# Transformer trunk with stick-breaking attention, retention and mixture-of-experts layers

A Trainium2 kernel in Tile, and a series of changes to it. Each change is traced through the code, then its result is given.

The kernel runs four sublayers over 256 tokens of width 1024: stick-breaking attention, a mixture of 16 experts, retention, and a second mixture. Each `phase` opens a fresh SBUF pool and a fresh PSUM pool whose tags and buffer counts, apart from the `small` tiles, come from the tables STICK, RETEN, SPARSE and BANKS, beside the lasting pools `cp`, `wp` and `mp`. Most weights arrive through a ring of "w" and "wx" tiles loaded from the sync queue; TensorE multiplies most of them, ScalarE and VectorE empty PSUM, and `ada_part` pieces are slotted between projections by `fill`. `moe` gathers up to 64 tokens per expert by one-hot matmuls, two experts per step, and `spill` handles any overflow in a runtime `tc.If`. Order comes from tracked tile accesses and slot releases; the code writes no semaphores.

## The inputs

The reference program's inputs, by name, type and shape:

~~~text
x: float32 [1, 256, 1024]
c: float32 [1, 1024]
positions: int32 [1, 256]
ada_w: float32 [2, 2, 1024, 3072]
ada_b: float32 [2, 2, 3072]
ln_g: float32 [2, 2, 1024]
ln_b: float32 [2, 2, 1024]
sb_w_in: float32 [1, 1024, 3072]
sb_w_out: float32 [1, 1024, 1024]
ret_w_in: float32 [1, 1024, 6144]
ret_gn_g: float32 [1, 2048]
ret_w_out: float32 [1, 2048, 1024]
router_w: float32 [1024, 16]
router_b: float32 [16]
moe_w_gate: float32 [2, 16, 1024, 512]
moe_w_up: float32 [2, 16, 1024, 512]
moe_w_down: float32 [2, 16, 512, 1024]
~~~

## The kernel

This version passes the check below.

~~~python
import math
from contextlib import ExitStack
import numpy as np
import concourse.bass as bass
import concourse.tile as tile
from concourse import mybir
from concourse._compat import with_exitstack
F32 = mybir.dt.float32
F32R = mybir.dt.float32r
BF16 = mybir.dt.bfloat16
I32 = mybir.dt.int32
AF = mybir.ActivationFunctionType
OP = mybir.AluOpType
AX = mybir.AxisListType
PSUM = bass.MemoryType.PSUM
TCARGS = {"schedule_with_timeline_sim": True}
P = 128
D = 1024
S = 256
NB = S // P
NK = D // P
DEPTH = 2
RH = 8
NE = 16
NG = 4
CAP = 64
ALPHA = (2 * DEPTH) ** 0.25
EPS = 1e-5
RQK = 128
BIG = 1e30
SLOTS = 9
STICK = {"wp": (4, 1024), "opu": (2, 512), "hB": (2, 2048), "E": (2, 512), "aux": (1, 640), "sb": (5, 768),
         "k4": (4, 1024), "qz": (2, 2048), "hA": (2, 2048), "wx": (1, 2048)}
RETEN = {"wp": (4, 1024), "opu": (2, 512), "hA": (2, 2048), "E": (2, 512), "og": (2, 1024), "hB": (2, 2048),
         "sg": (2, 1024), "v": (2, 1024), "rat": (4, 384), "rq": (1, 1024), "rk": (1, 1024), "ro1": (3, 512),
         "ro2": (2, 512)}
SPARSE = {"xn": (2, 1024), "xg": (3, 1024), "t2": (6, 512), "oneh": (2, 256), "pc": (1, 256), "pt": (2, 256),
          "wx": (9, 2048)}
BANKS = {"STICK": {"ps": 3, "po": 1, "pz": 1, "px": 1}, "RETEN": {"ps": 4, "po": 2, "pz": 1}, "SPARSE": {"ps": 8}}
def _const_arrays():
    i = np.arange(P)
    eye = np.eye(P, dtype=np.float32)
    negtri = np.where(i[:, None] >= i[None, :], -1.0, 0.0).astype(np.float32)
    strict = (i[:, None] < i[None, :]).astype(np.float32)
    incl = (i[:, None] <= i[None, :]).astype(np.float32)
    iota = np.broadcast_to(np.arange(1, CAP + 1, dtype=np.float32), (P, CAP))
    w4 = np.broadcast_to(np.arange(NG, 0, -1, dtype=np.float32), (P, NG))
    low = np.broadcast_to((np.arange(4)[None, :] < np.arange(4)[:, None]).astype(np.float32).reshape(1, 16), (P, 16))
    lg = np.log(1.0 - np.exp2(-5.0 - np.arange(RH, dtype=np.float64)))
    gp = np.exp(i[:, None] * lg)
    gm = np.exp(-i[:, None] * lg) * RQK ** -0.5
    gmx = np.exp((P - i[:, None]) * lg) * RQK ** -0.5
    invf = 1.0 / (np.float32(10000.0) ** (np.arange(0, RQK, 2, dtype=np.float32) / np.float32(RQK)))
    invf = np.broadcast_to(invf.astype(np.float32), (P, RQK // 2))
    hide = np.where(strict > 0, 0.0, -BIG).astype(np.float32)
    causal = np.concatenate([hide, np.zeros((P, P), np.float32), hide], 1)
    parts = {"eye": eye, "ones": np.ones((P, P)), "strict": strict, "incl": incl, "iota": iota, "low": low, "w4": w4,
             "gp": gp, "gp2": gp * gp, "gm": gm, "gmx": gmx, "invf": invf,
             "negtri": negtri, "mones": -np.ones((P, P)), "causal": causal}
    off, o = {}, 0
    for n, a in parts.items():
        off[n] = (o, o + a.shape[1])
        o += a.shape[1]
    return np.ascontiguousarray(np.concatenate([np.asarray(a, np.float32) for a in parts.values()], 1)), off
_CONST, _OFF = _const_arrays()
_KEPT = _OFF["negtri"][0]
@with_exitstack
def tile_trunk(ctx, tc, x, c, positions, ada_w, ada_b, ln_g, ln_b, sb_w_in, sb_w_out, ret_w_in, ret_gn_g,
               ret_w_out, router_w, router_b, moe_w_gate, moe_w_up, moe_w_down, const, out, mark=None):
    nc = tc.nc
    V, A, T, G, SY = nc.vector, nc.scalar, nc.tensor, nc.gpsimd, nc.sync
    mark = mark or (lambda s: None)
    cp = ctx.enter_context(tc.tile_pool(name="cp", bufs=1))
    wp = ctx.enter_context(tc.tile_pool(name="wp", bufs=SLOTS))
    mp = ctx.enter_context(tc.tile_pool(name="mp", bufs=2))
    state = {"n": 0}
    def nm(s):
        state["n"] += 1
        return f"{s}{state['n']}"
    def ps(shape=(P, 512), tag="ps"):
        return state["psum"].tile(list(shape), F32, tag=tag, name=nm(tag), bufs=state["banks"][tag])
    TAGS = {"hh": "hA", "hl": "hA", "oh": "hB", "ol": "hB", "wh": "wp", "wl": "wp", "kT": "k4", "v4": "k4",
            "hm": "opu", "rows": "sb", "cpad": "sb", "hT": "xg", "sphT": "xg", "hidT": "t2", "mosg": "t2", "moy": "t2", "moyh": "t2", "moyl": "t2",
            "dy": "t2", "spu": "t2"}
    def phase(name):
        leave()
        state["bufs"], state["banks"], state["name"] = globals()[name], BANKS[name], name
        state["open"] = [tc.tile_pool(name=nm("ph"), bufs=1, reuse_waits="tile"),
                         tc.tile_pool(name=nm("pp"), bufs=1, space=PSUM, reuse_waits="tile")]
        state["cur"], state["psum"] = [p.__enter__() for p in state["open"]]
        state["ring"] = ["w"] * SLOTS + ["wx"] * state["bufs"].get("wx", (0, 0))[0]
        state["at"] = 0
        for tag, (bufs, n) in state["bufs"].items():
            for _ in range(bufs):
                state["cur"].tile([P, n], F32, tag=tag, name=nm("lay"), bufs=bufs)
    def leave():
        for p in reversed(state.get("open", [])):
            p.__exit__(None, None, None)
        state["open"] = []
    def big(shape, name, dt=F32):
        tag = TAGS.get(name, name)
        return state["cur"].tile(list(shape), dt, tag=tag, name=nm(name), bufs=state["bufs"][tag][0])
    def tmp(shape, tag, bufs=2, dt=F32):
        return mp.tile(list(shape), dt, tag=tag, name=nm(tag), bufs=bufs)
    def keep(shape, name, dt=F32):
        return cp.tile(list(shape), dt, tag=name, name=name)
    def load(src):
        tag = state["ring"][state["at"] % len(state["ring"])]
        state["at"] += 1
        if tag == "wx":
            t = big([P, 4, 512], "wx")
        else:
            t = wp.tile([P, 4, 512], F32, tag="w", name=nm("w"))
        SY.dma_start(t, src.rearrange("(k p) f -> p k f", p=P))
        return t
    phase("STICK")
    xrows = x[0].rearrange("(b p) d -> p b d", p=P)
    outrows = out[0].rearrange("(b p) d -> p b d", p=P)
    con = keep([P, _KEPT], "con")
    SY.dma_start(con[:, 0:2 * P], const[:, 0:2 * P])
    C = {n: con[:, a:b] for n, (a, b) in _OFF.items() if b <= _KEPT}
    ident, ones = C["eye"], C["ones"]
    crow = tmp([8, P], "crow", 1)
    SY.dma_start(crow, c[0].rearrange("(k p) -> k p", p=P))
    rows = big([P, 2, P], "rows")
    SY.dma_start(rows[0:96, 0, :], ada_b.rearrange("l s (k p) -> (l s k) p", p=P))
    colp = ps()
    T.transpose(colp[:, 0:8], crow, ident[0:8, 0:8])
    cact = keep([P, NK], "cact")
    A.activation(cact, colp[:, 0:8], AF.Silu)
    cpad = big([P, NK, 32], "cpad")
    G.memset(cpad, 0.0)
    V.tensor_copy(cpad[:, :, 0:1], cact.unsqueeze(2))
    posi = keep([P, NB], "posi", I32)
    wr = keep([P, NK, NE], "wr")
    rb = keep([P, NE], "rb")
    counts = keep([P, 2, P], "counts", BF16)
    col = keep([P, 176], "col")
    def vectors():
        SY.dma_start(rows[0:32, 1, :], ln_g.rearrange("l s (k p) -> (l s k) p", p=P))
        SY.dma_start(rows[32:64, 1, :], ln_b.rearrange("l s (k p) -> (l s k) p", p=P))
        SY.dma_start(rows[64:80, 1, :], ret_gn_g[0].rearrange("(k p) -> k p", p=P))
        cq = ps()
        T.transpose(cq[:, 0:96], rows[0:96, 0, :], ident[0:96, 0:96])
        T.transpose(cq[:, 96:176], rows[0:80, 1, :], ident[0:80, 0:80])
        V.tensor_copy(col, cq[:, 0:176])
        SY.dma_start(con[:, 2 * P:_KEPT], const[:, 2 * P:_KEPT])
        SY.dma_start(posi, positions[0].rearrange("(b p) -> p b", p=P))
        SY.dma_start(wr, router_w.rearrange("(k p) e -> p k e", p=P))
        SY.dma_start(rb, router_b.rearrange("(o e) -> o e", o=1).to_broadcast([P, NE]))
        V.tensor_copy(counts[:, 0, :], C["strict"])
        V.tensor_copy(counts[:, 1, :], ones)
    def gcol(i):
        return col[:, 96 + 8 * i:104 + 8 * i]
    def bcol(i):
        return col[:, 128 + 8 * i:136 + 8 * i]
    def row_ps(cols):
        pt = ps()
        for q in range(4):
            T.matmul(pt[:, q * P:(q + 1) * P], cols[:, q:q + 1].to_broadcast([P, P]), ident,
                     start=(q == 0), stop=(q == 3))
        return pt
    trig = keep([P, 3, NB, 64], "trig")
    def rotary_tables():
        posf = tmp([P, NB], "posf", 1)
        V.tensor_copy(posf, posi)
        ang, nrev, r = [tmp([P, 64], f"ang{q}", 1) for q in range(3)]
        for b in range(NB):
            V.tensor_scalar(ang, C["invf"], posf[:, b:b + 1], None, op0=OP.mult)
            for w, sh in ((0, 0.25), (2, 0.0)):
                V.tensor_scalar(nrev, ang, 1.0 / (2.0 * math.pi), sh, op0=OP.mult, op1=OP.add)
                V.tensor_scalar(nrev, nrev, 12582912.0, None, op0=OP.add)
                V.tensor_scalar(nrev, nrev, -12582912.0, None, op0=OP.add)
                c1, c2 = 6.25, 17.0 / 512.0
                c3 = 2.0 * math.pi - c1 - c2
                V.scalar_tensor_tensor(r, nrev, -c1, ang, op0=OP.mult, op1=OP.add)
                V.scalar_tensor_tensor(r, nrev, -c2, r, op0=OP.mult, op1=OP.add)
                V.scalar_tensor_tensor(r, nrev, -c3, r, op0=OP.mult, op1=OP.add)
                if sh:
                    V.tensor_scalar(r, r, math.pi / 2.0, None, op0=OP.add)
                V.tensor_scalar(r, r, 3.1415925, -3.1415925, op0=OP.min, op1=OP.max)
                A.activation(trig[:, w, b, :], r, AF.Sin)
            V.tensor_scalar(trig[:, 1, b, :], trig[:, 2, b, :], -1.0, None, op0=OP.mult)
    sums = {}
    def ada_part(i, j, on_pe):
        l, s = divmod(i, 2)
        if i not in sums:
            sums[i] = tmp([P, 24], "sums", 3)
        e = big([P, 512], "E")
        o = ps() if on_pe else None
        for kt in range(2):
            wt = load(ada_w[l, s, kt * 512:(kt + 1) * 512, j * 512:(j + 1) * 512])
            for kk in range(4):
                k = 4 * kt + kk
                if on_pe:
                    T.matmul(o[32 * kk:32 * kk + 32, :], cpad[:, k, :], wt[:, kk, :], start=(kt == 0), stop=(kt == 1))
                elif k == 0:
                    V.tensor_scalar(e, wt[:, kk, :], cact[:, 0:1], None, op0=OP.mult)
                else:
                    V.scalar_tensor_tensor(e, wt[:, kk, :], cact[:, k:k + 1], e, op0=OP.mult, op1=OP.add)
        if on_pe:
            A.activation(e, o, AF.Copy)
        def rest():
            tp = ps([P, 4, P], "po" if state["name"] == "RETEN" else "ps")
            for q in range(4):
                T.matmul(tp[:, q, :], e[:, q * P:(q + 1) * P], ones, start=(q == 0), stop=(q == 3))
            V.tensor_tensor(sums[i][:, 4 * j:4 * j + 4], tp[:, :, 0],
                            col[:, 24 * i + 4 * j:24 * i + 4 * j + 4], op=OP.add)
            if j >= 2:
                V.tensor_scalar(sums[i][:, 4 * j:4 * j + 4], sums[i][:, 4 * j:4 * j + 4], 1.0, None, op0=OP.add)
        return rest
    def ada_mod(i):
        m2 = sums[i]
        if i == 0:
            return m2[:, 8:16], m2[:, 0:8]
        mod = tmp([P, 16], "mod", 2)
        V.tensor_tensor(mod[:, 8:16], gcol(i - 1), m2[:, 8:16], op=OP.mult)
        V.tensor_tensor(mod[:, 0:8], bcol(i - 1), m2[:, 8:16], op=OP.mult)
        V.tensor_tensor(mod[:, 0:8], mod[:, 0:8], m2[:, 0:8], op=OP.add)
        return mod[:, 8:16], mod[:, 0:8]
    def gate_row(i):
        gate = tmp([P, D], "gate", 1)
        for j in range(2):
            A.activation(gate[:, j * 512:(j + 1) * 512], row_ps(sums[i][:, 16 + 4 * j:20 + 4 * j]), AF.Copy)
        return gate
    todo, late = [], []
    def plan(i, js, on_pe=False):
        todo.extend((i, j, on_pe) for j in js)
    def fill(n=1):
        for _ in range(n):
            while late:
                late.pop(0)()
            if todo:
                late.append(ada_part(*todo.pop(0)))
    def urgent():
        return tc.high_priority(offset=1500)
    def flush():
        while todo or late:
            fill()
    def split_to(hi, lo, src):
        A.activation(hi, src, AF.Copy)
        return V.tensor_tensor(lo, src, hi, op=OP.subtract).ins
    def pieces(src):
        wt = load(src)
        for h in range(2):
            wh = big([P, 2, 512], "wh", F32R)
            wl = big([P, 2, 512], "wl", F32R)
            split_to(wh, wl, wt[:, 2 * h:2 * h + 2, :])
            for kk in range(2):
                yield 2 * h + kk, wh[:, kk, :], wl[:, kk, :]
    def mm3(dst, lh, ll, rh, rl, start, stop):
        T.matmul(dst, lh, rh, start=start, stop=False)
        T.matmul(dst, lh, rl, start=False, stop=False)
        state["mm"] = T.matmul(dst, ll, rh, start=False, stop=stop).ins
    def dense_tok(hh, hl, w, j, skew=False):
        out_ps = [ps() for _ in range(NB)]
        for kt in range(2):
            work = [(4 * kt + kk, wh, wl, b)
                    for kk, wh, wl in pieces(w[kt * 512:(kt + 1) * 512, j * 512:(j + 1) * 512]) for b in range(NB)]
            if skew and kt == 1:
                work.sort(key=lambda t: (t[3], t[0]))
            for k, wh, wl, b in work:
                mm3(out_ps[b], hh[:, k, b * P:(b + 1) * P], hl[:, k, b * P:(b + 1) * P], wh, wl,
                    k == 0, k == NK - 1)
        return out_ps
    def dense_feat(hh, hl, w, j):
        out_ps = [ps([P, 2, S]) for _ in range(2)]
        for kt in range(2):
            for kk, wh, wl in pieces(w[kt * 512:(kt + 1) * 512, j * 512:(j + 1) * 512]):
                k = 4 * kt + kk
                for m in range(4):
                    mm3(out_ps[m // 2][:, m % 2, :], wh[:, m * P:(m + 1) * P], wl[:, m * P:(m + 1) * P],
                        hh[:, k, :], hl[:, k, :], k == 0 and m % 2 == 0, k == NK - 1 and m % 2 == 1)
        return [out_ps[m // 2][:, m % 2, :] for m in range(4)]
    def transposed(src, k2):
        tp = ps([P, 2, S])
        for q in range(2):
            k = 2 * k2 + q
            for b in range(NB):
                T.transpose(tp[:, q, b * P:(b + 1) * P], src[b][:, k * P:(k + 1) * P], ident)
        return tp
    def shaped(dst, src, sc, sh, k):
        if k % 2:
            V.tensor_scalar(dst, src, sc[:, k:k + 1], sh[:, k:k + 1], op0=OP.mult, op1=OP.add)
        else:
            A.activation(dst, src, AF.Identity, scale=sc[:, k:k + 1], bias=sh[:, k:k + 1])
    def modulated(src, sc, sh):
        hh = big([P, NK, S], "hh", F32R)
        hl = big([P, NK, S], "hl", F32R)
        for k2 in range(NK // 2):
            tp = transposed(src, k2)
            h = big([P, 2, S], "hm")
            for q in range(2):
                shaped(h[:, q, :], tp[:, q, :], sc, sh, 2 * k2 + q)
            last = split_to(hh[:, 2 * k2:2 * k2 + 2, :], hl[:, 2 * k2:2 * k2 + 2, :], h)
        return hh, hl, last
    power = keep([P, 4], "power")
    G.memset(power, -0.5)
    def rstd_of(var, n):
        s = tmp([P, n], f"rs{n}")
        v = tmp([P, n], f"rv{n}")
        V.tensor_scalar(v, var, EPS, None, op0=OP.add)
        G.tensor_tensor(s, v, power[:, 0:n], op=OP.pow)
        u = tmp([P, n], f"ru{n}")
        V.tensor_tensor(u, s, s, op=OP.mult)
        V.tensor_tensor(u, u, v, op=OP.mult)
        V.tensor_scalar(u, u, -0.5, 1.5, op0=OP.mult, op1=OP.add)
        V.tensor_tensor(s, s, u, op=OP.mult)
        return s
    res = keep([P, NB, D], "res")
    def stats_tiles():
        return [tmp([P, 2, 6], f"st{b}", 1) for b in range(NB)]
    def accumulate(b, j, add, st):
        js = slice(j * 512, (j + 1) * 512)
        V.tensor_tensor(res[:, b, js], res[:, b, js], add, op=OP.add)
        if st:
            V.bn_stats(st[b][:, j, :], res[:, b, js])
    def moments(st, b):
        mv = tmp([P, 2], "mv")
        V.bn_aggr(mv, st[b])
        return mv[:, 0:1], rstd_of(mv[:, 1:2], 1)
    def norm(i, kind, st):
        mark(f"ln{i}")
        phase(kind)
        xn = []
        for b in range(NB):
            m, r = moments(st, b)
            t = big([P, D], "xn" if kind == "SPARSE" else "v")
            last = V.tensor_scalar(t, res[:, b, :], m, r, op0=OP.subtract, op1=OP.mult)
            xn.append(t)
        return xn, last.ins
    def affine(i, xn):
        for j in range(2):
            js = slice(j * 512, (j + 1) * 512)
            g, o = row_ps(gcol(i)[:, 4 * j:4 * j + 4]), row_ps(bcol(i)[:, 4 * j:4 * j + 4])
            for b in range(NB):
                V.scalar_tensor_tensor(res[:, b, js], xn[b][:, js], ALPHA, g, op0=OP.mult, op1=OP.mult)
                V.scalar_tensor_tensor(res[:, b, js], o, ALPHA, res[:, b, js], op0=OP.mult, op1=OP.add)
    def out_proj(oh, ol, w, gate, j, st):
        js = slice(j * 512, (j + 1) * 512)
        for b, pt in enumerate(dense_tok(oh, ol, w, j, skew=bool(st) and j == 1)):
            u = big([P, 512], "opu")
            V.tensor_tensor(u, pt, gate[:, js], op=OP.mult)
            accumulate(b, j, u, st)
    def stick_in(hh, hl, half, fill):
        w = sb_w_in[0]
        qz = big([P, 8, S], "qz")
        G.memset(qz, 0.0)
        kT = big([P, 4, S], "kT")
        v = big([P, NB, 512], "v4")
        for m, t in enumerate(dense_feat(hh, hl, w, half)):
            A.activation(qz[0:64, 2 * m, :], t[0:64, :], AF.Copy, scale=0.125)
            A.activation(qz[64:128, 2 * m + 1, :], t[64:128, :], AF.Copy, scale=0.125)
        fill()
        for m, t in enumerate(dense_feat(hh, hl, w, 2 + half)):
            V.tensor_copy(kT[:, m, :], t)
        fill()
        for b, t in enumerate(dense_tok(hh, hl, w, 4 + half)):
            V.tensor_copy(v[:, b, :], t)
        fill()
        return qz, kT, v
    def stick_attn(oh, ol, aux, qz, kT, v, half):
        negtri, mones, causal = aux[:, 0:P], aux[:, P:2 * P], aux[:, 2 * P:5 * P]
        if half == 0:
            tc.keep_in_program_order(A.preload_act_table_set("natural_log_exp_and_others"))
        for m in range(4):
            z = ps([P, 2, 512], "pz")
            for q in range(2):
                T.matmul(z[:, q, 0:256], kT[:, m, 0:P], qz[:, 2 * m + q, :], start=True, stop=False)
                T.matmul(z[:, q, 256:384], kT[:, m, P:S], qz[:, 2 * m + q, P:S], start=False, stop=True)
            a = big([P, 2, 384], "sb")
            V.tensor_tensor(a, z[:, :, 0:384], causal.unsqueeze(1).to_broadcast([P, 2, 384]), op=OP.add)
            e = big([P, 2, 384], "sb")
            A.activation(e, a, AF.Abs)
            A.activation(e, e, AF.Exp, scale=-1.0)
            A.activation(e, e, AF.Ln, bias=1.0)
            V.scalar_tensor_tensor(e, a, 0.0, e, op0=OP.max, op1=OP.add)
            sx = ps([P, 2, 512], "px")
            for q in range(2):
                T.matmul(sx[:, q, 0:384], negtri, e[:, q, :], start=True, stop=False)
                T.matmul(sx[:, q, P:2 * P], mones, e[:, q, 256:384], start=False, stop=True)
            V.tensor_tensor(a, a, sx[:, :, 0:384], op=OP.add)
            A.activation(a, a, AF.Exp)
            o = ps([P, S], "po")
            for q in range(2):
                hc = (2 * m + q) * 64
                T.matmul(o[64 * q:64 * q + 64, :], v[:, 0, hc:hc + 64], a[:, q, 0:256], start=True, stop=False)
                T.matmul(o[64 * q:64 * q + 64, P:S], v[:, 1, hc:hc + 64], a[:, q, 256:384], start=False, stop=True)
            k = 4 * half + m
            split_to(oh[:, k, :], ol[:, k, :], o)
    def rotated(pts):
        ts = []
        for b, pt in enumerate(pts):
            t1 = big([P, 8, 64], "ro1")
            t2 = big([P, 4, 2, 64], "ro2")
            V.tensor_tensor(t1, pt.rearrange("p (h d) -> p h d", d=64),
                            trig[:, 0, b, :].unsqueeze(1).to_broadcast([P, 8, 64]), op=OP.mult)
            p4 = pt.rearrange("p (h u d) -> p h u d", u=2, d=64)
            for u in range(2):
                V.tensor_tensor(t2[:, :, u, :], p4[:, :, 1 - u, :],
                                trig[:, 1 + u, b, :].unsqueeze(1).to_broadcast([P, 4, 64]), op=OP.mult)
            V.tensor_tensor(t1, t1, t2.rearrange("p h u d -> p (h u) d"), op=OP.add)
            ts.append(t1)
        return ts
    def ret_transposes(name, ts):
        dst = big([P, 4, S], name)
        for b, t in enumerate(ts):
            tp = ps([P, 4, P], "po")
            for h in range(4):
                T.transpose(tp[:, h, :], t.rearrange("p (h u) d -> p h (u d)", u=2)[:, h, :], ident)
            A.activation(dst[:, :, b * P:(b + 1) * P], tp, AF.Copy)
        return dst
    def ret_scores(qT, kT, at, half, hp):
        mask = C["incl"].unsqueeze(1).to_broadcast([P, 2, P])
        z2 = ps([P, 2, 512], "pz")
        for u in range(2):
            h = 2 * hp + u
            gh = 4 * half + h
            z = z2[:, u, :]
            T.matmul(z[:, 0:256], kT[:, h, 0:P], qT[:, h, :], start=True, stop=True)
            T.matmul(z[:, 256:384], kT[:, h, P:S], qT[:, h, P:S], start=True, stop=True)
            t = big([P, 384], "rat")
            zd = z.rearrange("p (u n) -> p u n", n=P)[:, 0:3:2, :]
            td = t.rearrange("p (u n) -> p u n", n=P)[:, 0:3:2, :]
            V.scalar_tensor_tensor(td, zd, C["gm"][:, gh:gh + 1], mask, op0=OP.mult, op1=OP.mult)
            A.activation(t[:, P:2 * P], z[:, P:2 * P], AF.Copy, scale=C["gmx"][:, gh:gh + 1])
            at.append(t)
    def ret_values(at, v, half, b):
        o = ps([P, 4, 256], "pz")
        st = tmp([P, 4, 6], "rst")
        mv = tmp([P, 4, 2], "rmv")
        for h in range(4):
            oh = o[:, h, :]
            vh = [v[h // 2][:, mb, (h % 2) * 256:(h % 2) * 256 + 256] for mb in range(NB)]
            if b == 0:
                T.matmul(oh, at[h][:, 0:P], vh[0], start=True, stop=True)
            else:
                T.matmul(oh, at[h][:, P:2 * P], vh[0], start=True, stop=False)
                T.matmul(oh, at[h][:, 2 * P:3 * P], vh[1], start=False, stop=True)
        for h in range(4):
            V.bn_stats(st[:, h, :], o[:, h, :])
        for h in range(4):
            V.bn_aggr(mv[:, h, :], st[:, h, :])
        vv = tmp([P, 4], "rvv")
        V.tensor_tensor(vv, mv[:, :, 1], C["gp2"][:, 4 * half:4 * half + 4], op=OP.mult)
        r = rstd_of(vv, 4)
        V.tensor_tensor(r, r, C["gp"][:, 4 * half:4 * half + 4], op=OP.mult)
        return o, mv, r
    def ret_gated(o, mv, r, sg, b):
        og = big([P, D], "og")
        for h in range(4):
            s = sg[h // 2][:, b, (h % 2) * 256:(h % 2) * 256 + 256]
            A.activation(s, s, AF.Copy, scale=r[:, h:h + 1])
            V.scalar_tensor_tensor(og[:, h * 256:(h + 1) * 256], o[:, h, :], mv[:, h, 0:1], s,
                                   op0=OP.subtract, op1=OP.mult)
        return og
    def ret_joined(og, half):
        oh = big([P, NK, S], "hh" if half else "oh", F32R)
        ol = big([P, NK, S], "hl" if half else "ol", F32R)
        for k2 in range(NK // 2):
            tp = ps([P, 2, S], "po")
            for q in range(2):
                k = 2 * k2 + q
                for b in range(NB):
                    T.transpose(tp[:, q, b * P:(b + 1) * P], og[b][:, k * P:(k + 1) * P], ident)
            for q in range(2):
                k = 2 * k2 + q
                g = col[:, 160 + 8 * half + k:161 + 8 * half + k]
                A.activation(oh[:, k, :], tp[:, q, :], AF.Copy, scale=g)
                V.scalar_tensor_tensor(ol[:, k, :], tp[:, q, :], g, oh[:, k, :], op0=OP.mult, op1=OP.subtract)
        return oh, ol
    def ret_out(oo, half, gate, j, st):
        out_proj(*oo, ret_w_out[0, half * D:(half + 1) * D, :], gate, j, st)
    def retention(xn, hh, hl, st, last, done):
        w = ret_w_in[0]
        oo, held = [], None
        for half in range(2):
            mark(f"ret{half}")
            with tc.issue_after(last):
                qs = rotated(dense_tok(hh, hl, w, half))
                if half == 0:
                    affine(1, xn)
                else:
                    og.append(ret_gated(*ret_values(at, v, 0, 1), sg, 1))
            with tc.issue_after(done):
                fill()
            ks = rotated(dense_tok(hh, hl, w, 2 + half))
            qT = ret_transposes("rq", qs)
            if half == 1:
                oo.append(ret_joined(og, 0))
            fill()
            v, sg, at, og = [], [], [], []
            for u in range(2):
                t = big([P, NB, 512], "v")
                for b, pt in enumerate(dense_tok(hh, hl, w, 4 + 2 * half + u)):
                    A.activation(t[:, b, :], pt, AF.Copy)
                v.append(t)
                if u == 0:
                    kT = ret_transposes("rk", ks)
                else:
                    ret_scores(qT, kT, at, half, 0)
                    ret_scores(qT, kT, at, half, 1)
                fill()
            for u in range(2):
                t = big([P, NB, 512], "sg")
                for b, pt in enumerate(dense_tok(hh, hl, w, 8 + 2 * half + u)):
                    A.activation(t[:, b, :], pt, AF.Silu)
                sg.append(t)
                if u == 0:
                    first = ret_values(at, v, half, 0)
                else:
                    og.append(ret_gated(*first, sg, 0))
                fill()
        mark("rout")
        gate = gate_row(2)
        with tc.issue_after(state["mm"]):
            og.append(ret_gated(*ret_values(at, v, 1, 1), sg, 1))
            ret_out(oo[0], 0, gate, 0, None)
            fill()
            ret_out(oo[0], 0, gate, 1, None)
            oo.append(ret_joined(og, 1))
            flush()
        for j in range(2):
            ret_out(oo[1], 1, gate, j, st)
    def small(shape, tag, dt=F32):
        return state["cur"].tile(list(shape), dt, tag=tag, name=nm(tag), bufs=1)
    def routing(lp):
        BG = NB * NG
        Lb = small([P, NB, NE], "L")
        V.tensor_tensor(Lb, lp[:, :, 0:NE], rb.unsqueeze(1).to_broadcast([P, NB, NE]), op=OP.add)
        L = Lb.rearrange("p b (g f) -> p (b g) f", f=4)
        Le = L.unsqueeze(3).to_broadcast([P, BG, 4, 4])
        Lj = L.unsqueeze(2).to_broadcast([P, BG, 4, 4])
        def flat(a):
            return a.rearrange("p b g -> p (b g)")
        def by4(a):
            return flat(a).unsqueeze(2).to_broadcast([P, BG, 4])
        def bc(a):
            return a.to_broadcast([P, NB, NG])
        gm = small([P, NB, NG], "gm")
        V.tensor_reduce(flat(gm), L, axis=AX.X, op=OP.max)
        ex = small([P, BG, 4], "ex")
        V.tensor_tensor(ex, L, by4(gm), op=OP.subtract)
        A.activation(ex, ex, AF.Exp)
        mx = small([P, NB, 1], "mx")
        V.tensor_reduce(mx, gm, axis=AX.X, op=OP.max)
        gd = small([P, NB, NG], "gd")
        V.tensor_tensor(gd, gm, bc(mx), op=OP.subtract)
        A.activation(gd, gd, AF.Exp)
        gt = small([P, BG, 4, 4], "rgt")
        V.tensor_tensor(gt, Lj, Le, op=OP.is_gt)
        eq = small([P, BG, 4, 4], "req")
        V.tensor_tensor(eq, Lj, Le, op=OP.is_equal)
        eqf = eq.rearrange("p g e j -> p g (e j)")
        V.tensor_tensor(eqf, eqf, C["low"].unsqueeze(1).to_broadcast([P, BG, 16]), op=OP.mult)
        V.tensor_tensor(gt, gt, eq, op=OP.add)
        top2 = small([P, BG, 4], "top2")
        V.tensor_reduce(top2, gt, axis=AX.X, op=OP.add)
        V.tensor_scalar(top2, top2, 2.0, None, op0=OP.is_lt)
        V.tensor_tensor(ex, ex, top2, op=OP.mult)
        sm = small([P, NB, NG], "sm")
        V.tensor_reduce(flat(sm), ex, axis=AX.X, op=OP.add)
        score = small([P, NB, NG], "score")
        V.tensor_tensor(score, gd, sm, op=OP.mult)
        top = small([P, NB, 1], "top")
        V.tensor_reduce(top, score, axis=AX.X, op=OP.max)
        fe = small([P, NB, NG], "fe")
        V.tensor_tensor(fe, score, bc(top), op=OP.is_equal)
        V.tensor_tensor(fe, fe, C["w4"].unsqueeze(1).to_broadcast([P, NB, NG]), op=OP.mult)
        V.tensor_reduce(top, fe, axis=AX.X, op=OP.max)
        selg = small([P, NB, NG], "selg")
        V.tensor_tensor(selg, fe, bc(top), op=OP.is_equal)
        sel = small([P, NB, NE], "sel", BF16)
        V.tensor_tensor(sel.rearrange("p b (g f) -> p (b g) f", f=4), top2, by4(selg), op=OP.mult)
        cnt = ps([P, NB, NE])
        T.matmul(cnt.rearrange("p b e -> p (b e)"), counts[:, 0, :], sel.rearrange("p b e -> p (b e)"),
                 start=True, stop=False)
        T.matmul(cnt[:, 1, :], counts[:, 1, :], sel[:, 0, :], start=False, stop=True)
        pos = small([P, NB, NE], "pos")
        V.scalar_tensor_tensor(pos, cnt, 1.0, sel, op0=OP.add, op1=OP.mult)
        def rest():
            V.reciprocal(sm, sm)
            V.tensor_tensor(ex, ex, by4(sm), op=OP.mult)
            comb = small([P, NB, NE], "comb")
            V.tensor_tensor(comb.rearrange("p b (g f) -> p (b g) f", f=4), ex, by4(selg), op=OP.mult)
            tot = ps([P, NE])
            for b in range(NB):
                T.matmul(tot, counts[:, 1, :], sel[:, b, :], start=(b == 0), stop=(b == NB - 1))
            most = small([P, 1], "most")
            V.tensor_reduce(most, tot, axis=AX.X, op=OP.max)
            flag = small([P, 1], "flag", I32)
            V.tensor_scalar(flag, most, float(CAP), None, op0=OP.is_gt)
            over = small([P, NB, NE], "over")
            V.scalar_tensor_tensor(over, pos, float(CAP), comb, op0=OP.is_gt, op1=OP.mult)
            return comb, over, flag
        return pos, rest
    def spill(l, xn, sc, sh, over, flag, gate):
        fv = nc.values_load(flag[0:1, 0:1], skip_runtime_bounds_check_because="only compared with zero")
        with tc.If(fv > 0):
            for b in range(NB):
                hT = big([P, NK, P], "sphT")
                for k2 in range(NK // 2):
                    tp = ps([P, 2, P])
                    for q in range(2):
                        k = 2 * k2 + q
                        T.transpose(tp[:, q, :], xn[b][:, k * P:(k + 1) * P], ident)
                        shaped(hT[:, k, :], tp[:, q, :], sc, sh, k)
                with tc.For_i(0, NE, 1) as e:
                    def dyn(w, r0, c0):
                        t = big([P, 1, 512], "dy")
                        G.dma_start(t, w[l, bass.ds(e, 1), r0:r0 + P, c0:c0 + 512].rearrange(
                            "e (k p) f -> p (e k) f", p=P))
                        return t
                    def up(w):
                        o = ps()
                        for k in range(NK):
                            t = dyn(w, P * k, 0)
                            T.matmul(o, hT[:, k, :], t[:, 0, :], start=(k == 0), stop=(k == NK - 1))
                        return o
                    pg = up(moe_w_gate)
                    pu = up(moe_w_up)
                    s = big([P, 512], "mosg")
                    A.activation(s, pg, AF.Silu)
                    V.tensor_tensor(s, s, pu, op=OP.mult)
                    tp = ps([P, 4, P])
                    for f in range(4):
                        T.transpose(tp[:, f, :], s[:, f * P:(f + 1) * P], ident)
                    hidT = big([P, 4, P], "hidT")
                    V.tensor_copy(hidT, tp)
                    for j in range(2):
                        po = ps()
                        for f in range(4):
                            t = dyn(moe_w_down, P * f, j * 512)
                            T.matmul(po, hidT[:, f, :], t[:, 0, :], start=(f == 0), stop=(f == 3))
                        u = big([P, 512], "spu")
                        V.scalar_tensor_tensor(u, po, over[:, b, 0:1], gate[:, j * 512:(j + 1) * 512],
                                               op0=OP.mult, op1=OP.mult)
                        accumulate(b, j, u, None)
                    nxt = small([P, NE], "nxt")
                    V.tensor_copy(nxt[:, 0:NE - 1], over[:, b, 1:NE])
                    V.tensor_copy(nxt[:, NE - 1:NE], over[:, b, 0:1])
                    V.tensor_copy(over[:, b, :], nxt)
    def moe(l, i, xn, sc, sh, st, after):
        with urgent():
            hT = [big([P, 4, S], "hT") for _ in range(2)]
            lp = ps([P, NB, P])
            for k2 in range(NK // 2):
                tp = transposed(xn, k2)
                for q in range(2):
                    k = 2 * k2 + q
                    shaped(hT[k // 4][:, k % 4, :], tp[:, q, :], sc, sh, k)
                    for b in range(NB):
                        T.matmul(lp[:, b, :].rearrange("p (r e) -> p r e", e=NE),
                                 hT[k // 4][:, k % 4, b * P:(b + 1) * P],
                                 wr[:, k, :].unsqueeze(1).to_broadcast([P, P // NE, NE]),
                                 start=(k == 0 and b == 0), stop=(k == NK - 1 and b == NB - 1))
            pos, rest = routing(lp)
        def gather(p, between):
            oneh = big([P, NB, 2, CAP], "oneh")
            V.tensor_tensor(oneh, pos[:, :, 2 * p:2 * p + 2].unsqueeze(3).to_broadcast([P, NB, 2, CAP]),
                            C["iota"].unsqueeze(1).unsqueeze(1).to_broadcast([P, NB, 2, CAP]), op=OP.is_equal)
            xg = big([P, NK, P], "xg")
            for kt in range(2):
                gp = ps([P, 4, P])
                for kk in range(4):
                    k = 4 * kt + kk
                    for b in range(NB):
                        T.matmul(gp[:, kk, :], xn[b][:, k * P:(k + 1) * P], oneh[:, b].rearrange("p e s -> p (e s)"),
                                 start=(kk == 0 and b == 0), stop=(kk == 3 and b == NB - 1))
                for kk in range(4):
                    shaped(xg[:, 4 * kt + kk, :], gp[:, kk, :], sc, sh, 4 * kt + kk)
                if kt == 0:
                    between()
            return oneh, xg
        def spread(p, oneh):
            pc = big([P, NB, 2, CAP], "pc")
            V.tensor_tensor(pc, oneh, comb[:, :, 2 * p:2 * p + 2].unsqueeze(3).to_broadcast([P, NB, 2, CAP]),
                            op=OP.mult)
            tpc = ps([P, NB, P])
            for b in range(NB):
                T.transpose(tpc[:, b, :], pc[:, b].rearrange("p e s -> p (e s)"), ident)
            cs = tmp([P, 1], "cs")
            V.tensor_reduce(cs, tpc, axis=AX.XY, op=OP.add)
            pt = big([P, NB, P], "pt", F32R)
            V.tensor_scalar(pt, tpc, 0.0, None, op0=OP.is_gt)
            return pt, cs
        mark(f"m{i}g")
        with urgent():
            nxt = gather(0, lambda: None)
        comb, over, flag = rest()
        held = []
        for p in range(NE // 2):
            mark(f"m{i}p{p}")
            oneh, xg = nxt
            last = p == NE // 2 - 1
            def up(w):
                o = ps()
                for kt in range(2):
                    ts = [load(w[l, 2 * p + u, 512 * kt:512 * kt + 512, :]) for u in range(2)]
                    for kk in range(4):
                        k = 4 * kt + kk
                        for u in range(2):
                            T.matmul(o[64 * u:64 * u + 64, :], xg[:, k, u * CAP:(u + 1) * CAP],
                                     ts[u][:, kk, :], start=(k == 0), stop=(k == NK - 1))
                return o
            pg = up(moe_w_gate)
            while held:
                held.pop(0)()
            sgt = big([P, 512], "mosg")
            A.activation(sgt, pg, AF.Silu)
            if p == 0:
                gate = gate_row(i)
            pu = up(moe_w_up)
            if p == 0:
                affine(i - 1, xn)
            V.tensor_tensor(sgt, sgt, pu, op=OP.mult)
            pt, cs = spread(p, oneh)
            hidT = big([P, 4, P], "hidT")
            def turn():
                tph = ps([P, 4, P])
                for f in range(4):
                    T.transpose(tph[:, f, :], sgt[:, f * P:(f + 1) * P], ident)
                V.tensor_copy(hidT, tph)
            if last:
                turn()
            else:
                nxt = gather(p + 1, turn)
            for j in range(2):
                py = ps()
                ts = [load(moe_w_down[l, 2 * p + u, :, j * 512:(j + 1) * 512]) for u in range(2)]
                for f in range(4):
                    for u in range(2):
                        T.matmul(py[64 * u:64 * u + 64, :], hidT[:, f, u * CAP:(u + 1) * CAP], ts[u][:, f, :],
                                 start=(f == 0), stop=(f == 3))
                y = big([P, 512], "moy")
                V.scalar_tensor_tensor(y, py, cs, gate[:, j * 512:(j + 1) * 512], op0=OP.mult, op1=OP.mult)
                yh = big([P, 512], "moyh", F32R)
                yl = big([P, 512], "moyl", F32R)
                split_to(yh, yl, y)
                def scatter(j=j, yh=yh, yl=yl, pt=pt, s=st if last else None):
                    for b in range(NB):
                        so = ps()
                        T.matmul(so, pt[:, b, :], yh, start=True, stop=False)
                        T.matmul(so, pt[:, b, :], yl, start=False, stop=True)
                        accumulate(b, j, so, s)
                held.append(scatter)
                if j == 1:
                    held.pop(0)()
            if last or p == 1:
                while held:
                    held.pop(0)()
            if p == 1:
                spill(l, xn, sc, sh, over, flag, gate)
            after(p)
    mark("ada0")
    plan(0, range(4), on_pe=True)
    fill()
    vectors()
    fill(2)
    SY.dma_start(res, xrows)
    aux = big([P, 5 * P], "aux")
    fill()
    SY.dma_start(aux, const[:, _KEPT:])
    flush()
    sc, sh = ada_mod(0)
    mark("mod0")
    hh, hl, _ = modulated([res[:, b, :] for b in range(NB)], sc, sh)
    A.activation(res, res, AF.Copy, scale=ALPHA)
    plan(0, range(4, 6))
    plan(1, range(6))
    plan(2, range(4))
    oh = big([P, NK, S], "oh", F32R)
    ol = big([P, NK, S], "ol", F32R)
    for half in range(2):
        mark(f"sin{half}")
        qkv = stick_in(hh, hl, half, fill)
        mark(f"sat{half}")
        stick_attn(oh, ol, aux, *qkv, half)
    mark("sout")
    fill(2)
    gate = gate_row(0)
    st = stats_tiles()
    for j in range(2):
        out_proj(oh, ol, sb_w_out[0], gate, j, st)
        fill()
    flush()
    with urgent():
        xn, last = norm(0, "SPARSE", st)
        sc, sh = ada_mod(1)
    mark("moe1")
    st = stats_tiles()
    moe(0, 1, xn, sc, sh, st, lambda p: rotary_tables() if p == 4 else None)
    with urgent():
        xn, last = norm(1, "RETEN", st)
        sc, sh = ada_mod(2)
        mark("mod2")
        hh, hl, done = modulated(xn, sc, sh)
    plan(2, range(4, 6))
    plan(3, range(6))
    st = stats_tiles()
    retention(xn, hh, hl, st, last, done)
    with urgent():
        xn, last = norm(2, "SPARSE", st)
        sc, sh = ada_mod(3)
    mark("moe3")
    st = stats_tiles()
    moe(1, 3, xn, sc, sh, st, lambda p: None)
    mark("ln3")
    rows_ = []
    for cols in (gcol(3), bcol(3)):
        t = big([P, D], "xn")
        for j in range(2):
            A.activation(t[:, j * 512:(j + 1) * 512], row_ps(cols[:, 4 * j:4 * j + 4]), AF.Copy)
        rows_.append(t)
    for b in range(NB):
        m, r = moments(st, b)
        for j in range(2):
            js = slice(j * 512, (j + 1) * 512)
            y = res[:, b, js]
            V.scalar_tensor_tensor(y, y, m, rows_[0][:, js], op0=OP.subtract, op1=OP.mult)
            V.scalar_tensor_tensor(y, y, r, rows_[1][:, js], op0=OP.mult, op1=OP.add)
            SY.dma_start(outrows[:, b, js], y)
    leave()
_INS = ['x', 'c', 'positions', 'ada_w', 'ada_b', 'ln_g', 'ln_b', 'sb_w_in', 'sb_w_out', 'ret_w_in', 'ret_gn_g',
        'ret_w_out', 'router_w', 'router_b', 'moe_w_gate', 'moe_w_up', 'moe_w_down']
def kernel(**inputs):
    import concourse.bacc as bacc
    from concourse.bass_utils import run_bass_kernel_spmd
    nc = bacc.Bacc("TRN2", target_bir_lowering=False, num_devices=1)
    arrays, args = {}, []
    for name in _INS:
        arrays[f"in_{name}"] = np.ascontiguousarray(inputs[name])
    arrays["in_const"] = _CONST
    for name, a in arrays.items():
        args.append(nc.dram_tensor(name, a.shape, mybir.dt.from_np(a.dtype), kind="ExternalInput").ap())
    o = nc.dram_tensor("out_0_dram", (1, S, D), F32, kind="ExternalOutput").ap()
    with tile.TileContext(nc, **TCARGS) as tc:
        tile_trunk(tc, *args, o)
    r = run_bass_kernel_spmd(nc, [arrays], core_ids=[0])
    return r.results[0]["out_0_dram"]
~~~

## The check

Each version is built for the chip and then run in the instruction-level simulator with its race detector on. The run must end, and the outputs must be finite and agree with the reference within bounds. A version can fail by a data race (a PSUM bank conflict among them), a semaphore race, a deadlock, NaN or inf, wrong values, a read of memory that it has not written, or a refusal by the build. The simulator fills memory that was never written with NaN and refuses most reads of bytes that still belong to an earlier tile. Tile gives a tile its slot at its first write; tiles of one tag take their slots in the order in which the code first writes them, while other ready work may be reordered; a deadlock over slots is found when the kernel is built.

## Change 1, to the kernel above

~~~diff
--- before.py
+++ after.py
@@ -99,6 +99,7 @@
         state["open"] = []
     def big(shape, name, dt=F32):
         tag = TAGS.get(name, name)
+        tag = tag if tag in state["bufs"] else "t2"
         return state["cur"].tile(list(shape), dt, tag=tag, name=nm(name), bufs=state["bufs"][tag][0])
     def tmp(shape, tag, bufs=2, dt=F32):
         return mp.tile(list(shape), dt, tag=tag, name=nm(tag), bufs=bufs)
@@ -201,7 +202,7 @@
         if on_pe:
             A.activation(e, o, AF.Copy)
         def rest():
-            tp = ps([P, 4, P], "po" if state["name"] == "RETEN" else "ps")
+            tp = ps([P, 4, P], "ps" if state["name"] == "SPARSE" else "po")
             for q in range(4):
                 T.matmul(tp[:, q, :], e[:, q * P:(q + 1) * P], ones, start=(q == 0), stop=(q == 3))
             V.tensor_tensor(sums[i][:, 4 * j:4 * j + 4], tp[:, :, 0],
@@ -252,9 +253,9 @@
         T.matmul(dst, lh, rh, start=start, stop=False)
         T.matmul(dst, lh, rl, start=False, stop=False)
         state["mm"] = T.matmul(dst, ll, rh, start=False, stop=stop).ins
-    def dense_tok(hh, hl, w, j, skew=False):
-        out_ps = [ps() for _ in range(NB)]
-        for kt in range(2):
+    def dense_tok(hh, hl, w, j, skew=False, out_ps=None, kts=(0, 1)):
+        out_ps = out_ps or [ps() for _ in range(NB)]
+        for kt in kts:
             work = [(4 * kt + kk, wh, wl, b)
                     for kk, wh, wl in pieces(w[kt * 512:(kt + 1) * 512, j * 512:(j + 1) * 512]) for b in range(NB)]
             if skew and kt == 1:
@@ -263,9 +264,9 @@
                 mm3(out_ps[b], hh[:, k, b * P:(b + 1) * P], hl[:, k, b * P:(b + 1) * P], wh, wl,
                     k == 0, k == NK - 1)
         return out_ps
-    def dense_feat(hh, hl, w, j):
-        out_ps = [ps([P, 2, S]) for _ in range(2)]
-        for kt in range(2):
+    def dense_feat(hh, hl, w, j, out_ps=None, kts=(0, 1)):
+        out_ps = out_ps or [ps([P, 2, S]) for _ in range(2)]
+        for kt in kts:
             for kk, wh, wl in pieces(w[kt * 512:(kt + 1) * 512, j * 512:(j + 1) * 512]):
                 k = 4 * kt + kk
                 for m in range(4):
@@ -284,10 +285,9 @@
             V.tensor_scalar(dst, src, sc[:, k:k + 1], sh[:, k:k + 1], op0=OP.mult, op1=OP.add)
         else:
             A.activation(dst, src, AF.Identity, scale=sc[:, k:k + 1], bias=sh[:, k:k + 1])
-    def modulated(src, sc, sh):
-        hh = big([P, NK, S], "hh", F32R)
-        hl = big([P, NK, S], "hl", F32R)
-        for k2 in range(NK // 2):
+    def modulated(src, sc, sh, into=None, k2s=range(NK // 2)):
+        hh, hl = into or [big([P, NK, S], n, F32R) for n in ("hh", "hl")]
+        for k2 in k2s:
             tp = transposed(src, k2)
             h = big([P, 2, S], "hm")
             for q in range(2):
@@ -342,20 +342,22 @@
             u = big([P, 512], "opu")
             V.tensor_tensor(u, pt, gate[:, js], op=OP.mult)
             accumulate(b, j, u, st)
-    def stick_in(hh, hl, half, fill):
+    def stick_in(hh, hl, half, fill, begun=None):
         w = sb_w_in[0]
+        kts = (1,) if begun else (0, 1)
+        pq, pk, pv = begun or (None, None, None)
         qz = big([P, 8, S], "qz")
         G.memset(qz, 0.0)
         kT = big([P, 4, S], "kT")
         v = big([P, NB, 512], "v4")
-        for m, t in enumerate(dense_feat(hh, hl, w, half)):
+        for m, t in enumerate(dense_feat(hh, hl, w, half, pq, kts)):
             A.activation(qz[0:64, 2 * m, :], t[0:64, :], AF.Copy, scale=0.125)
             A.activation(qz[64:128, 2 * m + 1, :], t[64:128, :], AF.Copy, scale=0.125)
         fill()
-        for m, t in enumerate(dense_feat(hh, hl, w, 2 + half)):
+        for m, t in enumerate(dense_feat(hh, hl, w, 2 + half, pk, kts)):
             V.tensor_copy(kT[:, m, :], t)
         fill()
-        for b, t in enumerate(dense_tok(hh, hl, w, 4 + half)):
+        for b, t in enumerate(dense_tok(hh, hl, w, 4 + half, False, pv, kts)):
             V.tensor_copy(v[:, b, :], t)
         fill()
         return qz, kT, v
@@ -753,43 +755,58 @@
                 spill(l, xn, sc, sh, over, flag, gate)
             after(p)
     mark("ada0")
-    plan(0, range(4), on_pe=True)
-    fill()
+    ready = [ada_part(0, j, True) for j in (0, 2)]
+    SY.dma_start(res[:, :, 0:512], xrows[:, :, 0:512])
     vectors()
-    fill(2)
-    SY.dma_start(res, xrows)
-    aux = big([P, 5 * P], "aux")
-    fill()
-    SY.dma_start(aux, const[:, _KEPT:])
-    flush()
+    for f in ready:
+        f()
     sc, sh = ada_mod(0)
     mark("mod0")
-    hh, hl, _ = modulated([res[:, b, :] for b in range(NB)], sc, sh)
+    rx = [res[:, b, :] for b in range(NB)]
+    hh, hl, _ = modulated(rx, sc, sh, k2s=(0, 1))
+    pq = [ps([P, 2, S]) for _ in range(2)]
+    pk = ps([P, 2, 2, S], "pz")
+    pv = ps([P, 2, 512], "px")
+    begun = (pq, [pk[:, u] for u in range(2)], [pv[:, u] for u in range(2)])
+    dense_feat(hh, hl, sb_w_in[0], 0, begun[0], (0,))
+    dense_feat(hh, hl, sb_w_in[0], 2, begun[1], (0,))
+    dense_tok(hh, hl, sb_w_in[0], 4, False, begun[2], (0,))
+    ready = [ada_part(0, j, True) for j in (1, 3)]
+    SY.dma_start(res[:, :, 512:D], xrows[:, :, 512:D])
+    aux = big([P, 5 * P], "aux")
+    SY.dma_start(aux, const[:, _KEPT:])
+    for f in ready:
+        f()
+    with urgent():
+        modulated(rx, sc, sh, (hh, hl), (2, 3))
     A.activation(res, res, AF.Copy, scale=ALPHA)
     plan(0, range(4, 6))
     plan(1, range(6))
-    plan(2, range(4))
     oh = big([P, NK, S], "oh", F32R)
     ol = big([P, NK, S], "ol", F32R)
     for half in range(2):
         mark(f"sin{half}")
-        qkv = stick_in(hh, hl, half, fill)
+        qkv = stick_in(hh, hl, half, fill, None if half else begun)
         mark(f"sat{half}")
         stick_attn(oh, ol, aux, *qkv, half)
     mark("sout")
-    fill(2)
+    flush()
     gate = gate_row(0)
     st = stats_tiles()
     for j in range(2):
         out_proj(oh, ol, sb_w_out[0], gate, j, st)
-        fill()
-    flush()
     with urgent():
         xn, last = norm(0, "SPARSE", st)
         sc, sh = ada_mod(1)
     mark("moe1")
     st = stats_tiles()
-    moe(0, 1, xn, sc, sh, st, lambda p: rotary_tables() if p == 4 else None)
+    plan(2, range(4))
+    def between(p):
+        if p == 6:
+            rotary_tables()
+        elif p < 6:
+            fill()
+    moe(0, 1, xn, sc, sh, st, between)
     with urgent():
         xn, last = norm(1, "RETEN", st)
         sc, sh = ada_mod(2)
~~~

The opening of the STICK phase is reordered into half-width passes with projections begun early in `pq`, `pk` and `pv`, and some of `ada_part` moves into the first `moe`. Two things are to be checked: whether "t2" slots suffice for `moe` and `spill` while an `e` tile awaits `rest`, and whether the "ps" banks left beside `pq` serve the second `ada_part` pair and `modulated`.

After p = 0, `between` calls `fill()`, and `ada_part(2, 0, False)` writes `e = big([P, 512], "E")`. SPARSE lists no "E", so `e` takes one of six "t2" slots. Its readers, the four matmuls of `rest`, are called by the next `fill()`, in `after(p)` of p = 1, and `spill` is called before that line. One `tc.For_i` body asks for 24 "dy" tiles, one "mosg", one "hidT" and two "spu", 28 in all, so it uses all six slots. The `tc.If` is scheduled as one unit and needs those six free at its start; `e`, written earlier, leaves five. `rest` must first write `tp`, a "ps" tile that follows the body's "ps" tiles in code order. The block waits for `e`, `e` for `rest`, and `rest` for the block.

In STICK, `pq` keeps two of three "ps" buffers. The third passes from `o` to `o` at `A.activation(e, o, AF.Copy)`, then to each `tp` of `transposed`; `rest` uses "po". That place holds, but the circle in the first `moe` cannot be scheduled.

Verdict: it deadlocks.

Result: the version deadlocked.

~~~text
DeadlockException: Deadlock detected!
Tile wx531_2468 (needed by I-2469, InstDMACopy from kernel.py::115) is waiting for a slot of tag 'wx' of pool 'ph249' (bufs=9); all of that tag's slots are held by wx487_2284, wx489_2291, wx490_2293, wx491_2303, wx492_2305, wx495_2318, wx496_2320, wx497_2330, wx498_2332.
Tile pc540_2514 (needed by I-2515, InstTensorTensor from kernel.py::679) is waiting for a slot of tag 'pc' of pool 'ph249' (bufs=1); all of that tag's slots are held by pc499_2343.
Tile oneh586_2696 (needed by I-2697, InstTensorTensor from kernel.py::662) is waiting for a slot of tag 'oneh' of pool 'ph249' (bufs=2); all of that tag's slots are held by oneh504_2353, oneh545_2524.
[cut]
~~~

## Change 2, to the kernel above

~~~diff
--- before.py
+++ after.py
@@ -597,8 +597,8 @@
     def spill(l, xn, sc, sh, over, flag, gate):
         fv = nc.values_load(flag[0:1, 0:1], skip_runtime_bounds_check_because="only compared with zero")
         with tc.If(fv > 0):
+            hT = big([P, NK, P], "sphT")
             for b in range(NB):
-                hT = big([P, NK, P], "sphT")
                 for k2 in range(NK // 2):
                     tp = ps([P, 2, P])
                     for q in range(2):
~~~

In `spill`, the tile `hT` is created once before the loop over `b` instead of once per iteration. Two things are to be checked: whether the `shaped` writes to `hT` for the second `b` wait for the matmuls reading it in the first `tc.For_i`, and whether the single `sphT` tile gets an "xg" slot inside the `tc.If` while the `xg` of `gather(p + 1)` is live.

For b = 0, `shaped` writes `hT[:, k, :]` for k = 0 to 7, odd k on VectorE and even k on ScalarE. In each of 16 trips, `up(moe_w_gate)` and `up(moe_w_up)` read all eight slices on TensorE. For b = 1 the same eight slices are written again, after that `tc.For_i` in the code, and a second loop reads them. All these accesses are on one tracked tile, so each rewrite is a write after a recorded read and waits for the first loop's matmuls. The second loop's reads wait in turn for the eight rewrites. No matmul sees slices of both blocks.

"xg" has three slots. When `spill` is called at p = 1, `nxt = gather(p + 1, turn)` has written the `xg` of p = 2, which holds one. The `xg` of p = 1 was last read by the matmuls of `pu`, which need nothing from the `tc.If`, so its slot comes free. The block asks for one `sphT` of 8 × 128 = 1024 floats, the slot's size: one held plus one asked is two of three.

Verdict: it passes the check.

Result: the version passed the check.

## Change 3, to the kernel above

~~~diff
--- before.py
+++ after.py
@@ -99,6 +99,7 @@
         state["open"] = []
     def big(shape, name, dt=F32):
         tag = TAGS.get(name, name)
+        tag = tag if tag in state["bufs"] else "t2"
         return state["cur"].tile(list(shape), dt, tag=tag, name=nm(name), bufs=state["bufs"][tag][0])
     def tmp(shape, tag, bufs=2, dt=F32):
         return mp.tile(list(shape), dt, tag=tag, name=nm(tag), bufs=bufs)
@@ -201,7 +202,7 @@
         if on_pe:
             A.activation(e, o, AF.Copy)
         def rest():
-            tp = ps([P, 4, P], "po" if state["name"] == "RETEN" else "ps")
+            tp = ps([P, 4, P], "ps" if state["name"] == "SPARSE" else "po")
             for q in range(4):
                 T.matmul(tp[:, q, :], e[:, q * P:(q + 1) * P], ones, start=(q == 0), stop=(q == 3))
             V.tensor_tensor(sums[i][:, 4 * j:4 * j + 4], tp[:, :, 0],
~~~

`big` falls back to tag "t2" when a phase lacks the requested tag, and `rest` in `ada_part` takes its PSUM tile from "po" in STICK as well as RETEN. Two things are to be checked: whether the single "po" buffer in STICK is always freed between `rest` and the `o` tiles of `stick_attn`, and whether every existing `big` call still resolves to its former tag.

In STICK, `tp` of `rest` is 4 × 128 floats, 2 KiB, one whole PSUM bank by the Trainium skill's page "PSUM — Partial Sum Buffer"; `o` of `stick_attn` is 256 floats. "po" thus stays one bank, and the tags take 3 + 1 + 2 + 2 = 8. Four matmuls write `tp` from `e` and `ones`, and one `V.tensor_tensor` with `col` reads it; no attention result is an input. `o` is written by four matmuls and read by the two instructions of `split_to`; no later `rest` result is an input. `rest` is called from `fill` and `flush`, never inside `for m in range(4):` of `stick_attn`. The slot changes hands in code order, and each holder is released by readers that need nothing from a later holder.

Without the new line, `state["bufs"][tag][0]` raises a KeyError for a missing tag, and the kernel above builds, so every existing call names a listed tag. "E" stands in STICK and RETEN, the two phases that run `ada_part`, and "wx" is requested only where the ring contains it. In RETEN the new expression still selects "po".

Verdict: it passes the check.

Result: the version passed the check.

## Change 4, on top of change 2

~~~diff
--- before.py
+++ after.py
@@ -80,8 +80,8 @@
     def ps(shape=(P, 512), tag="ps"):
         return state["psum"].tile(list(shape), F32, tag=tag, name=nm(tag), bufs=state["banks"][tag])
     TAGS = {"hh": "hA", "hl": "hA", "oh": "hB", "ol": "hB", "wh": "wp", "wl": "wp", "kT": "k4", "v4": "k4",
-            "hm": "opu", "rows": "sb", "cpad": "sb", "hT": "xg", "sphT": "xg", "hidT": "t2", "mosg": "t2", "moy": "t2", "moyh": "t2", "moyl": "t2",
-            "dy": "t2", "spu": "t2"}
+            "hm": "opu", "rows": "sb", "cpad": "sb", "hT": "t2", "sphT": "xg", "hidT": "t2", "mosg": "t2", "moy": "t2", "moyh": "t2", "moyl": "t2",
+            "dy": "t2", "rank": "pc", "spu": "t2"}
     def phase(name):
         leave()
         state["bufs"], state["banks"], state["name"] = globals()[name], BANKS[name], name
@@ -547,9 +547,9 @@
         gd = small([P, NB, NG], "gd")
         V.tensor_tensor(gd, gm, bc(mx), op=OP.subtract)
         A.activation(gd, gd, AF.Exp)
-        gt = small([P, BG, 4, 4], "rgt")
+        pair = big([P, 2, BG, 4, 4], "rank")
+        gt, eq = pair[:, 0], pair[:, 1]
         V.tensor_tensor(gt, Lj, Le, op=OP.is_gt)
-        eq = small([P, BG, 4, 4], "req")
         V.tensor_tensor(eq, Lj, Le, op=OP.is_equal)
         eqf = eq.rearrange("p g e j -> p g (e j)")
         V.tensor_tensor(eqf, eqf, C["low"].unsqueeze(1).to_broadcast([P, BG, 16]), op=OP.mult)
@@ -642,16 +642,16 @@
                     V.tensor_copy(over[:, b, :], nxt)
     def moe(l, i, xn, sc, sh, st, after):
         with urgent():
-            hT = [big([P, 4, S], "hT") for _ in range(2)]
             lp = ps([P, NB, P])
             for k2 in range(NK // 2):
                 tp = transposed(xn, k2)
+                hT = big([P, 2, S], "hT")
                 for q in range(2):
                     k = 2 * k2 + q
-                    shaped(hT[k // 4][:, k % 4, :], tp[:, q, :], sc, sh, k)
+                    shaped(hT[:, q, :], tp[:, q, :], sc, sh, k)
                     for b in range(NB):
                         T.matmul(lp[:, b, :].rearrange("p (r e) -> p r e", e=NE),
-                                 hT[k // 4][:, k % 4, b * P:(b + 1) * P],
+                                 hT[:, q, b * P:(b + 1) * P],
                                  wr[:, k, :].unsqueeze(1).to_broadcast([P, P // NE, NE]),
                                  start=(k == 0 and b == 0), stop=(k == NK - 1 and b == NB - 1))
             pos, rest = routing(lp)
~~~

The router's `hT` becomes four smaller "t2" tiles, and `gt` and `eq` in `routing` become halves of one `pair` tile of tag "pc". Two things are to be checked: whether the last read of `pair` frees the only "pc" slot before `spread` writes `pc`, and whether each `hT` holds the two `k` slices its matmuls into `lp` read until they finish.

`pair` is 2 × 8 × 4 × 4 = 256 floats, the size of the one "pc" slot. VectorE writes its halves as `gt` and `eq`, adds `eq` into `gt`, and reads it last in `V.tensor_reduce(top2, gt, axis=AX.X, op=OP.add)`. Its inputs are `L` and `C["low"]`, so nothing in `spread` is needed to finish it. `pc` is first written in `spread`, later in the code, from `comb`, which comes from `ex` after its product with `top2`. The slot is therefore released before `pc` takes it.

Each `hT` is [P, 2, S], 512 floats, exactly a "t2" buffer. `shaped` fills `hT[:, 0, :]` and `hT[:, 1, :]` for k = 2·k2 and 2·k2 + 1, and four matmuls, two per `q`, read those slices with `wr[:, k, :]` into `lp`. Four `hT` tiles on six slots never displace one another. A later "mosg" or "moy" takes the slot of an `hT` only once that tile's matmuls have finished, and those matmuls need only `xn`, `sc`, `sh`, `wr` and `ident`. The sums in `lp` keep all eight k.

Verdict: it passes the check.

Result: the version passed the check.

## Change 5, on top of change 4

~~~diff
--- before.py
+++ after.py
@@ -34,8 +34,8 @@
 RETEN = {"wp": (4, 1024), "opu": (2, 512), "hA": (2, 2048), "E": (2, 512), "og": (2, 1024), "hB": (2, 2048),
          "sg": (2, 1024), "v": (2, 1024), "rat": (4, 384), "rq": (1, 1024), "rk": (1, 1024), "ro1": (3, 512),
          "ro2": (2, 512)}
-SPARSE = {"xn": (2, 1024), "xg": (3, 1024), "t2": (6, 512), "oneh": (2, 256), "pc": (1, 256), "pt": (2, 256),
-          "wx": (9, 2048)}
+SPARSE = {"xn": (2, 1024), "xg": (2, 1024), "t2": (6, 512), "oneh": (2, 256), "pc": (1, 256), "pt": (2, 256),
+          "wx": (10, 2048)}
 BANKS = {"STICK": {"ps": 3, "po": 1, "pz": 1, "px": 1}, "RETEN": {"ps": 4, "po": 2, "pz": 1}, "SPARSE": {"ps": 8}}
 def _const_arrays():
     i = np.arange(P)
~~~

In the SPARSE table, "xg" drops from three buffers to two and "wx" grows from nine to ten. Two things are to be checked: whether two "xg" slots suffice where `spill` writes `sphT` while the `xg` of `gather(p + 1)` is live across the `tc.If`, and whether the SPARSE pool with its `small` tiles fits in SBUF beside `cp`, `wp` and `mp`.

In the version it starts from, only `xg` and `sphT` use "xg". Call the slots A and B: `gather(0, lambda: None)` fills A, and `gather(p + 1, turn)` at p = 0 fills B. At p = 1 the next gather takes A, whose readers were the `pg` and `pu` matmuls of p = 0. B holds the `xg` of p = 1, read last by `pu` of that step, which precedes `spill` and needs nothing from it. So A is live across the `tc.If` and B comes free. The block asks for one `sphT`, made before its loop over `b`: one plus one is two. The gather at p = 2 takes B after the block.

The tags take 8 + 8 + 12 + 2 + 1 + 2 + 80 = 113 KiB and the `small` tiles 1.1875, together 114.1875 KiB. `cp` takes 14.0625, `wp` 72 and `mp` 6.625 KiB. The sum is 206.875 KiB, and the Trainium skill's page "SBUF — State Buffer" leaves about 208 after the descriptor scratch. About 1 KiB remains.

Verdict: it passes the check.

Result: the version passed the check.
